# A change to a kernel

A Trainium2 kernel in raw Bass. Each change is traced through the code before it is run; then its result is given, and at the end why.

## The inputs

From the reference program:

~~~python
D_MODEL = 1024
BATCH = 1
SEQ = 512
DEPTH = 1
CTX_LEN = 256
GRID_W = 64
N_HEADS = 8
HEAD_DIM = 64
D_ATT = N_HEADS * HEAD_DIM
WIN_ROWS_MAX = 8
WIN_COLS = 16
D_CONV = 512
CONV_WIDTH = 31
N_GROUPS = 4
EXPERTS_PER_GROUP = 8
N_EXPERTS = N_GROUPS * EXPERTS_PER_GROUP
TOP_K_IN_GROUP = 2
D_EXPERT = 512
MOE_BLOCK = 128
NORM_EPS = 1e-6
NEG_INF = -1e30
Q0 = 0
K0 = Q0 + D_ATT
V0 = K0 + D_ATT
GLU0 = V0 + D_ATT
GA0 = GLU0 + 2 * D_CONV
GB0 = GA0 + D_MODEL
D_IN = GB0 + D_MODEL
MIX_WIDTH = D_MODEL
POOL_WIDTH = MIX_WIDTH // 2
POOL_WINDOWS = (2, 4, 8, 16)
N_POOL_GROUPS = len(POOL_WINDOWS)
POOL_GROUP_WIDTH = POOL_WIDTH // N_POOL_GROUPS
ATTN_WIDTH = MIX_WIDTH - POOL_WIDTH
N_HEADS_2 = ATTN_WIDTH // HEAD_DIM
IN_WIDTH = POOL_WIDTH + 3 * ATTN_WIDTH + N_HEADS_2
D_FF = 4 * D_MODEL
BLOCK_Q = 128
LN_EPS = 1e-5
NEG_INF_2 = -1e30
ALPHA = float((2.0 * DEPTH) ** 0.25)
BETA = float((8.0 * DEPTH) ** -0.25)
_drawn_inputs = setup_inputs
def setup_inputs(seed=0):
    out = dict(first_inputs(seed))
    for name, value in second_inputs(seed + 1).items():
        if name != "x":
            out[name + "_2"] = value
    return out
def setup_inputs(seed=0):
    import zlib
    import numpy as np
    out = dict(_drawn_inputs(seed))
    spreads = {}
    factors = {'ctx': 2.951,
     'b_mod': 4.598,
     'norm_mix': 8.0,
     'rpb': 8.0,
     'conv_b': 8.0,
     'conv_ln_g': 8.0,
     'conv_ln_b': 8.0,
     'norm_ffn': 3.773,
     'b_router_group': 8.0,
     'b_router_expert': 8.0,
     'final_norm': 2.734,
     'b_f_2': 64.0,
     'pool_scale_2': 3.064,
     'ln2_b_2': 2.667}
    for name, (base, spread) in spreads.items():
        noise = np.random.default_rng([zlib.crc32(name.encode()), seed]).standard_normal(out[name].shape)
        drawn = base * np.exp(spread * noise) if base else spread * noise
        out[name] = __import__('jax').numpy.asarray(drawn.astype(out[name].dtype))
    for name, factor in factors.items():
        out[name] = (out[name] * factor).astype(out[name].dtype)
    return out
~~~

## The kernel

This version passes the check below. Parts that the changes do not touch are left out, as marked.

~~~python
from contextlib import ExitStack
import concourse.bass as bass
from concourse import mybir
F32 = mybir.dt.float32
F32R = mybir.dt.float32r
I32 = mybir.dt.int32
U32 = mybir.dt.uint32
ALU = mybir.AluOpType
ACT = mybir.ActivationFunctionType
AX = mybir.AxisListType
P = 128
D = 1024
SEQ = 512
CTX = 256
KC = D // P
TC = SEQ // P
HEADS = 8
# ... lines 18 to 24 left out
RAW = 6
SPLIT = 4
# ... lines 27 to 35 left out
def mixer_stage(nc, cst, x_mid, mod_col, cols, flex, g_hi, g_lo, vals, kq, route, w, dram, sems, kept_sems,
                expert_landed):
    used = []
    with ExitStack() as ctx:
        def sb(name, shape, dt=F32):
            return ctx.enter_context(nc.sbuf_tensor("mixer_" + name, shape, dt))
        def sem(name):
            used.append(sems.enter_context(nc.semaphore("mixer_" + name)))
            return used[-1]
        def kept_sem(name):
            return kept_sems.enter_context(nc.semaphore("mixer_" + name))
        bank = [ctx.enter_context(nc.psum_tensor(f"mixer_bank{i}", [P, 512], F32)) for i in range(8)]
        ident, ones = cst["ident"], cst["ones"]
        raw = [sb(f"raw{i}", [P, 2048]) for i in range(2)]
        w_hi = [sb(f"w_hi{i}", [P, 2048], F32R) for i in range(2)]
        w_lo = [sb(f"w_lo{i}", [P, 2048], F32R) for i in range(2)]
# ... lines 52 to 145 left out
        c_landed = [sem(f"c_landed{i}") for i in range(2)]
# ... lines 147 to 153 left out
        raw_landed = [sem(f"raw_landed{i}") for i in range(2)]
# ... lines 155 to 174 left out
        hi_done = sem("hi_done")
        lo_done = sem("lo_done")
# ... lines 177 to 250 left out
        def _(sp):
            sp.dma_start(cols[:], w["cols"]).then_inc(cols_landed, 16)
            sp.dma_start(c_wide[:], w["c_wide"][:, 0:D]).then_inc(c_landed[0], 16)
# ... lines 254 to 259 left out
            def early_split(u):
                sp.dma_start(as_k8(raw[u][:]), w_in[:, :, SPLITS[u][1]:SPLITS[u][1] + 256]).then_inc(raw_landed[u], 16)
            early_unit(0)
            sp.wait_ge(cols_landed, 16)
            sp.dma_start(x_mid[:, 0:4, :], x_tc[:, 0:4, :]).then_inc(xt_landed[0], 16)
            sp.wait_ge(c_landed[0], 16)
            sp.dma_start(x_mid[:, 4:8, :], x_tc[:, 4:8, :]).then_inc(xt_landed[1], 16)
# ... lines 267 to 274 left out
            sp.wait_ge(raw_landed[0], 16)
# ... lines 276 to 280 left out
            sp.wait_ge(raw_landed[1], 16)
# ... lines 282 to 286 left out
            sp.dma_start(cctx_wide, w["c_wide"][:, D:2 * D]).then_inc(c_landed[1], 16)
            sp.wait_ge(early_landed[3], 16)
            sp.dma_start(ctx_t, c_t).then_inc(ct_landed, 16)
            for r, (kind, idx) in enumerate(RING):
# ... lines 291 to 293 left out
                if before == "split":
                    sp.wait_ge(lo_done, b_idx + 1)
                else:
                    sp.wait_ge(late_done, 2 * (b_idx - 7))
                if kind == "mod":
                    sp.dma_start(raw[r % 2][:].rearrange("p (f k) -> p f k", f=2), w_mod_t[idx])\
                      .then_inc(raw_landed[r % 2], 16)
# ... lines 301 to 306 left out
                sp.dma_start(dst, src).then_inc(raw_landed[r % 2], 16)
# ... lines 308 to 349 left out
        def _(act):
# ... lines 351 to 353 left out
            act.wait_ge(c_landed[0], 16)
            act.activation(c_wide[:], c_wide[:], ACT.Silu).then_inc(silu_ready, 1)
            for c in range(KC):
                act.wait_ge(xt_landed[c // 4], 16)
                act.activation(sq_lat[:, c, :], x_mid[:, c, :], ACT.Square).then_inc(xsq_ready, 1)
            def high(s):
# ... lines 360 to 362 left out
                act.wait_ge(raw_landed[r % 2], 16 * (r // 2 + 1))
                act.activation(w_hi[s % 2][:], raw[r % 2][:], ACT.Copy).then_inc(hi_done, 1)
            act.wait_ge(xvar_ready, 1)
            act.activation(rs_col[:], rs_col[:], ACT.Sqrt).then_inc(xstd_ready, 1)
            def h_pair(p):
                act.wait_ge(s1_ready, p + 1)
                for c in (2 * p, 2 * p + 1):
# ... lines 370 to 372 left out
                    act.activation(tmp[c % 2], x_mid[:, c, :], ACT.Identity, scale=s1[:, c:c + 1],
                                   bias=mod_col[:, c:c + 1]).then_inc(tmp_ready, 1)
                    act.wait_ge(tmp_ready, c + 1)
                    act.activation(h_hi[:, c, :], tmp[c % 2], ACT.Copy).then_inc(hhi_done, 1)
# ... lines 377 to 385 left out
            act.wait_ge(c_landed[1], 16)
# ... lines 387 to 426 left out
            def turned_even(n):
# ... lines 428 to 432 left out
                act.activation(turned(n, 0), bank[2][:], ACT.Copy).then_inc(pt_even, 1)
            def att_high(pair):
# ... lines 435 to 437 left out
                act.activation(g_hi[:, pair, :], bank[5][:], ACT.Copy).then_inc(athi_done, 1)
# ... lines 439 to 478 left out
            def merged_high(c):
                act.wait_ge(m_done, c + 1)
                act.activation(h_hi[:, c, :], m[:, c, :], ACT.Copy).then_inc(mhi_done, 1)
            def residual(c):
                act.wait_ge(read_dve, reads_upto("dve", first_tile[22] + c))
                if c < KC - 1:
                    act.activation(xs[:, c, :], x_mid[:, c, :], ACT.Identity, scale=s2[:, c:c + 1]).then_inc(xs_done, 1)
                if c >= 3:
                    act.wait_ge(rsum_done, c - 2)
                act.activation(sq_new[c % 2] if c else sq_sum, x_mid[:, c, :], ACT.Square).then_inc(rsq_done, 1)
# ... lines 489 to 503 left out
        def _(dve):
# ... lines 505 to 519 left out
            def low(s):
                r = ring_pos["split", s]
                dve.wait_ge(hi_done, s + 1)
                dve.tensor_tensor(w_lo[s % 2][:], raw[r % 2][:], w_hi[s % 2][:].bitcast(F32), ALU.subtract)\
                    .then_inc(lo_done, 1)
# ... lines 525 to 541 left out
            def x_normed(c):
                dve.tensor_tensor(x_mid[:, c, :], x_mid[:, c, :], bank[4][:], ALU.mult).then_inc(xn_done, 1)
# ... lines 544 to 603 left out
            def ctx_low(c):
                dve.wait_ge(hhi_done, c + 1)
                dve.scalar_tensor_tensor(out=gc_lo[:, c - KC, :], in0=tmp[c % 2][:, 0:CTX],
                                         scalar=mod_ctx[:, c - KC:c - KC + 1], in1=gc_hi[:, c - KC, :].bitcast(F32),
                                         op0=ALU.add, op1=ALU.subtract).then_inc(hlo_done, 1)
# ... lines 609 to 699 left out
            def late_unit(u):
                r = ring_pos["mod", u]
                dve.wait_ge(raw_landed[r % 2], 16 * (r // 2 + 1))
# ... lines 703 to 749 left out
            for c in range(4):
                dve.wait_ge(cvhi_done, c + 1)
                dve.tensor_tensor(by_columns(g_lo[:, 4 + c, :]), by_rows(y_conv[:, c, :]),
                                  by_columns(g_hi[:, 4 + c, :].bitcast(F32)), ALU.subtract).then_inc(cvlo_done, 1)
# ... lines 754 to 813 left out
            dve.tensor_scalar(xs[:, KC - 1, :], x_mid[:, KC - 1, :], s2[:, KC - 1:KC], None, ALU.mult).then_inc(xs_last, 1)
# ... lines 815 to 823 left out
        def _(pe):
# ... lines 825 to 870 left out
            def unit(s):
                name = names[s]
                pe.wait_ge(lo_done, s + 1)
                if s == 18:
                    pe.wait_ge(atlo_done, 4)
                if s == 20:
                    pe.wait_ge(cvlo_done, 4)
                for t in range(first_tile[s], first_tile[s + 1]):
                    k = t - first_tile[s]
                    bank_free(t)
                    dst = bank[bank_no(t)]
                    if name in ("k", "v") and k == 2:
                        pe.wait_ge(hlo_done, 2 * KC)
                    if name == "k" and k == 2:
                        for c in range(KC):
                            feature_chunk(dst[:, 0:256], s, 0, gc_hi, gc_lo, c)
                        for c in range(KC):
                            ins = feature_chunk(dst[:, 256:512], s, 1, gc_hi, gc_lo, c)
                    elif name == "v":
                        values_of_tokens(dst[:, 0:256], s, 2 * k)
                        ins = values_of_tokens(dst[:, 256:512], s, 2 * k + 1)
                    elif name in ("att", "conv"):
                        ins = half_features(dst[:], s, k, 0 if name == "att" else 4)
                    else:
                        for c in range(KC):
                            if s == 22 and k == 0:
                                pe.wait_ge(mlo_done, c + 1)
                            ins = feature_chunk(dst[:], s, k, h_hi, h_lo, c)
                            if s == NS - 1 and k == 1 and c in (3, 6):
                                router(KC - 3 if c == 3 else KC - 2)
                    ins.then_inc(acc_ready, 1)
                    if s == 22 and k == 0:
                        pe.wait_ge(shift_ready, 1)
                        pe.wait_ge(read_act, reads_upto("act", LAST0 - 1))
                        pe.matmul(bank[6][:, 0:36], ones[:], shift_sum, start=True, stop=True).then_inc(offset_ready, 1)
                    if s > 22 and (s, k) != (NS - 1, 1):
                        router(2 * (s - 22) + k - 2)
# ... lines 908 to 913 left out
            def first_tiles(chunks, tiles):
                pe.wait_ge(lo_done, TILES[tiles[-1]][0] + 1)
# ... lines 916 to 940 left out
            def fill(first, last):
                for f in range(first, last):
                    t, c = GATE0 + f // 8, f % 8
                    s, k = TILES[t]
                    if c == 0:
                        bank_free(t)
                        if k == 0:
                            pe.wait_ge(lo_done, s + 1)
# ... lines 949 to 1019 left out
            for s in range(18, NS):
                unit(s)
            for part, (sem_of, count, src) in enumerate(((rsum_done, KC - 2, sq_sum), (rsq_done, KC, sq_new[1]))):
                pe.wait_ge(sem_of, count)
                for t in range(TC):
                    ins = pe.matmul(bank[5][:, t:t + 1], src[:, 128 * t:128 * t + 128], ones[:, 0:1],
                                    start=(part == 0 and t == 0), stop=(part == 1 and t == TC - 1))
# ... lines 1027 to 1033 stand in the diff
        def sem(name):
            return sems.enter_context(nc.semaphore("moe_" + name))
        bank = [ctx.enter_context(nc.psum_tensor(f"moe_bank{i}", [P, 512], F32)) for i in range(8)]
        ident, ones = cst["ident"], cst["ones"]
        gates = cst["gates"]
        raw = [t[:, 2048 * i:2048 * i + 2048] for t in (vals, kq) for i in range(2)]
        w_hi = [sb(f"expert_hi{i}", [P, 2048], F32R) for i in range(SPLIT)]
        w_lo = [sb(f"expert_lo{i}", [P, 2048], F32R) for i in range(SPLIT)]
        pool0 = work
# ... lines 1043 to 1047 left out
        raw = raw + [pool0[:, 6144:8192], shared[:]]
# ... lines 1049 to 1054 left out
        logits, r_std = route["logits"], route["r_std"]
# ... lines 1056 to 1069 left out
        upto = kq[:, 4096:4352].rearrange("p (e g) -> p e g", g=8)
        ranks = kq[:, 4352:4608].rearrange("p (e g) -> p e g", g=8)
# ... lines 1072 to 1075 left out
        firsts = kq[:, 4608:4864].rearrange("p (e g) -> p e g", g=8)
# ... lines 1077 to 1124 left out
        hi_done = sem("expert_hi_done")
        lo_done = sem("expert_lo_done")
# ... lines 1127 to 1137 left out
        scattered = [sem(f"scattered{i}") for i in range(2)]
# ... lines 1139 to 1141 left out
        def unit(i, s, j):
            return 4 + 12 * i + 6 * s + j
        def unit_slot(s, j):
            return (4 + 6 * s + j) % RAW, (4 + 6 * s + j) % SPLIT
        def unit_landed(i, s, j):
            return 16 * (12 // RAW * i + (4 + 6 * s + j) // RAW + 1)
        block = ctx.enter_context(nc.Block())
        @block.sync
        def _(sp):
            sp.dma_start(shift[:], dram["shift"].rearrange("o (p c) -> p (o c)", p=P)).then_inc(shift_landed, 16)
            def expert_unit(u, slot, src, e, h):
                if u is not None:
                    sp.wait_ge(lo_done, u + 1)
                sp.dma_start(raw[slot], src[slice(e, e + 1) if isinstance(e, int) else bass.ds(e, 1), h])\
                  .then_inc(raw_landed[slot], 16)
            for t in range(TC):
                sp.wait_ge(xst_evac, 2 * t + 2)
                sp.dma_start(dram["h2"][t * 128:(t + 1) * 128, :], h2_rows[:, t, :]).then_inc(h2_stored, 16)
            for n in range(2):
                expert_unit(None, 4 + n, wg, 1, n)
            for n in range(2, 4):
                expert_unit(4 + n, (4 + n) % RAW, wu, 1, n % 2)
            def block_units(i, s, here, later):
                for h in range(2):
                    expert_unit(unit(i, s, 4 + h), unit_slot(s, 4 + h)[0], wd, here, h)
                for j, src in enumerate((wg, wg, wu, wu)):
                    expert_unit(unit(i, s + 1, j), unit_slot(s + 1, j)[0], src, later, j % 2)
# ... lines 1169 to 1176 left out
                    later = sp.value_load(exp_i[0:1, bass.ds(2 * i + s + 2, 1)], min_val=0, max_val=31)
                    block_units(i, s, here, later)
            here = sp.value_load(exp_i[0:1, bass.ds(2 * last, 1)], min_val=0, max_val=31)
            later = sp.value_load(exp_i[0:1, bass.ds(2 * last + 1, 1)], min_val=0, max_val=31)
            for h in range(2):
# ... lines 1182 to 1187 stand in the diff
            def step(ins):
                n[0] += 1
                ins.then_inc(pool_step, 1)
                pool.wait_ge(pool_step, n[0])
            def numbers(out, pattern, base, by_partition):
# ... lines 1193 to 1200 left out
            numbers(row_code[:].rearrange("p (t k) -> p t k", k=2), [[128, TC], [SEQ, 2]], -2048, 1)
            step(pool.memset(not_first, 1.0))
            pool.memset(not_first[:, :, 0:1], 0.0).then_inc(tables_ready, 1)
            last_token, last_row = pool.to_reg(SEQ - 1), pool.to_reg(2 * SEQ - 1)
            def gather_rows(s, tokens):
                pool.indirect_dma_start(out=x_rows[s], out_offset=None, in_=dram["h2"][:, :],
                                        in_offset=bass.IndirectOffsetOnAxis(ap=tokens, axis=0),
                                        bounds_check=last_token, oob_is_err=False).then_inc(gathered[s], 16)
            for s in range(2):
                pool.dma_start(dram["mark"][s], iota_row[0:1, :]).then_inc(scattered[s], 16)
# ... lines 1211 to 1216 left out
            for s in past_sems:
                pool.sem_clear(s)
            def turns(i):
                for s in range(2):
# ... lines 1221 to 1229 left out
                    pool.indirect_dma_start(out=dram["y"][:, :],
                                            out_offset=bass.IndirectOffsetOnAxis(ap=row_col[s][:, 0:1], axis=0),
                                            in_=y_rows[s], in_offset=None,
                                            bounds_check=last_row, oob_is_err=False).then_inc(scattered[s], 16)
# ... lines 1234 to 1239 left out
            for s in range(2):
# ... lines 1241 to 1244 left out
                pool.indirect_dma_start(out=dram["y"][:, :],
                                        out_offset=bass.IndirectOffsetOnAxis(ap=row_col[s][:, 0:1], axis=0),
                                        in_=y_rows[s], in_offset=None,
                                        bounds_check=last_row, oob_is_err=False).then_inc(scattered[s], 16)
            for s in range(2):
                pool.wait_ge(scattered[s], 16 * last + 32)
# ... lines 1251 to 1253 left out
        def _(act_e):
            act_e.activation(ones_r[:], ones[:], ACT.Copy)
            act_e.wait_ge(below_ready, 1)
            act_e.activation(below_r[:], below[:], ACT.Copy).then_inc(copies_ready, 1)
# ... lines 1258 to 1262 left out
            def split_hi(i, s, j):
                r, q = unit_slot(s, j)
                act_e.wait_ge(raw_landed[r], unit_landed(i, s, j))
                act_e.wait_ge(unit_used, unit(i, s, j) + 1)
                act_e.activation(w_hi[q][:], raw[r], ACT.Copy).then_inc(hi_done, 1)
# ... lines 1268 to 1272 left out
            def first_hi(n):
                act_e.wait_ge(raw_landed[n], 16)
                act_e.wait_ge(unit_used, n + 1)
                act_e.activation(w_hi[n][:], raw[n], ACT.Copy).then_inc(hi_done, 1)
# ... lines 1277 to 1294 left out
            def turns(i):
                for s in range(2):
                    b = 2 * i + s
                    split_hi(i, s, 4)
                    act_e.wait_ge(unit_used, SPLIT + unit(i, s, 1) + 1)
# ... lines 1300 to 1302 left out
                    act_e.activation(a_hi[s][:], bank[5][:], ACT.Copy).then_inc(ahi_done, 1)
# ... lines 1304 to 1308 left out
                    act_e.wait_ge(unit_used, SPLIT + unit(i, s, 5) + 1)
                    act_e.wait_ge(scattered[s], 16 * i + 16)
                    act_e.activation(y_rows[s][:, 0:512], bank[6][:], ACT.Copy)
                    act_e.activation(y_rows[s][:, 512:1024], bank[7][:], ACT.Copy).then_inc(y_s, 1)
# ... lines 1313 to 1320 left out
            act_e.wait_ge(unit_used, SPLIT + unit(last, 0, 1) + 1)
# ... lines 1322 to 1324 left out
            act_e.activation(a_hi[0][:], bank[5][:], ACT.Copy).then_inc(ahi_done, 1)
# ... lines 1326 to 1328 left out
            act_e.wait_ge(unit_used, SPLIT + unit(last, 0, 5) + 1)
            act_e.wait_ge(scattered[0], 16 * last + 16)
            act_e.activation(y_rows[0][:, 0:512], bank[6][:], ACT.Copy)
            act_e.activation(y_rows[0][:, 512:1024], bank[7][:], ACT.Copy).then_inc(y_s, 1)
            act_e.wait_ge(at_ready, 2 * last + 2)
            act_e.activation(a_hi[1][:], bank[5][:], ACT.Copy).then_inc(ahi_done, 1)
            act_e.wait_ge(unit_used, SPLIT + unit(last, 1, 1) + 1)
            act_e.wait_ge(scattered[1], 16 * last + 16)
            act_e.activation(y_rows[1][:, 0:512], bank[6][:], ACT.Copy)
            act_e.activation(y_rows[1][:, 512:1024], bank[7][:], ACT.Copy).then_inc(y_s, 1)
        @block.vector
        def _(dve):
# ... lines 1341 to 1346 left out
            dve.sem_inc(lo_done, RAW)
# ... lines 1348 to 1386 left out
            dve.tensor_tensor(e2[:], emax[:, :, 1:2].rearrange("p t o -> p (t o)"),
                              emax[:, :, 0:1].rearrange("p t o -> p (t o)"), ALU.subtract).then_inc(gd_ready, 1)
# ... lines 1389 to 1442 left out
            def split_lo(i, s, j):
                r, q = unit_slot(s, j)
                dve.wait_ge(hi_done, unit(i, s, j) + 1)
                dve.tensor_tensor(w_lo[q][:], raw[r], w_hi[q][:].bitcast(F32), ALU.subtract)\
                   .then_inc(lo_done, 1)
# ... lines 1448 to 1455 left out
            def first_lo(n):
                dve.wait_ge(hi_done, n + 1)
                dve.tensor_tensor(w_lo[n][:], raw[n], w_hi[n][:].bitcast(F32), ALU.subtract)\
                   .then_inc(lo_done, 1)
            def gated(s, b, used):
                dve.wait_ge(silu_done, b + 1)
                dve.wait_ge(unit_used, used)
                dve.tensor_tensor(act[s], bank[4][:], silu_g[s], ALU.mult).then_inc(act_done, 1)
            def act_low(s, b):
                dve.wait_ge(ahi_done, b + 1)
                dve.tensor_tensor(a_lo[s][:], bank[5][:].rearrange("p (c t) -> p c t", c=4),
                                  a_hi[s][:].bitcast(F32), ALU.subtract).then_inc(alo_done, 1)
# ... lines 1468 to 1510 left out
        def _(pe):
# ... lines 1512 to 1548 left out
            def transpose_x(s, turn):
                pe.wait_ge(gathered[s], 16 * turn + 16)
                rows = x_rows[s].rearrange("p (q c) -> p c q", c=KC)
# ... lines 1552 to 1563 left out
            for h in range(2):
                pe.wait_ge(lo_done, RAW + h + 1)
                gate_like(bank[2][:], 0, h, h).then_inc(unit_used, 1)
            transpose_x(1, 0)
            for h in range(2):
                pe.wait_ge(lo_done, RAW + 2 + h + 1)
# ... lines 1570 to 1576 left out
            def turns(i, once=None):
                for s in range(2):
                    b = 2 * i + s
                    pe.wait_ge(xlo_done, b + 2)
                    for h in range(2):
                        _, q = unit_slot(s, h)
                        pe.wait_ge(lo_done, RAW + unit(i, s, h) + 1)
# ... lines 1584 to 1589 left out
                    for h in range(2):
                        _, q = unit_slot(s, 2 + h)
                        pe.wait_ge(lo_done, RAW + unit(i, s, 2 + h) + 1)
# ... lines 1593 to 1597 left out
                    for h in range(2):
                        _, q = unit_slot(s, 4 + h)
                        pe.wait_ge(lo_done, RAW + unit(i, s, 4 + h) + 1)
# ... lines 1601 to 1609 left out
            for h in range(2):
                pe.wait_ge(lo_done, RAW + unit(last, 0, h) + 1)
                gate_like(bank[3][:], 1, unit_slot(0, h)[1], h).then_inc(unit_used, 1)
            transpose_act(0, 2 * last)
            for h in range(2):
                pe.wait_ge(lo_done, RAW + unit(last, 0, 2 + h) + 1)
# ... lines 1616 to 1618 left out
            for h in range(2):
                pe.wait_ge(lo_done, RAW + unit(last, 0, 4 + h) + 1)
                down_like(0, unit_slot(0, 4 + h)[1], h).then_inc(unit_used, 1)
            transpose_act(1, 2 * last + 1)
            pe.wait_ge(alo_done, 2 * last + 2)
            pe.wait_ge(y_s, 2 * last + 2)
# ... lines 1625 to 1631 stand in the diff
            return ctx.enter_context(nc.sbuf_tensor("second_" + name, shape, dt))
        def sem(name):
            used.append(ctx.enter_context(nc.semaphore("second_" + name)))
            return used[-1]
        bank = [ctx.enter_context(nc.psum_tensor(f"second_bank{i}", [P, 512], F32)) for i in range(8)]
        ident, ones, gates = cst["ident"], cst["ones"], cst["gates"]
        RAWC, SPC = 4, 2
        raw = [sb(f"c_raw{i}", [P, KC, 256]) for i in range(RAWC)]
        w_hi = [sb(f"c_hi{i}", [P, KC, 256], F32R) for i in range(SPC)]
# ... lines 1641 to 1649 stand in the diff
        q_t = tile(0, 2048).rearrange("p (c t) -> p c t", c=4)
        k_t = tile(2048, 2048).rearrange("p (c t) -> p c t", c=4)
        v_t = tile(4096, 2048).rearrange("p (t d) -> p t d", t=TC)
        u_t = tile(6144, 2048).rearrange("p (c t) -> p c t", c=4)
        cum = tile(8192, 512)
# ... lines 1655 to 1659 left out
        forget = [g_rows[:, 4096 * (h % 2) + 2048 + 512 * (h // 2):4096 * (h % 2) + 2560 + 512 * (h // 2)]
                  for h in range(HEADS)]
# ... lines 1662 to 1665 left out
        rstd = sb("c_rstd", [P, SEQ])
        w_forget = sb("w_forget", [P, KC, HEADS])
        wf_hi = sb("wf_hi", [P, KC, HEADS], F32R)
        wf_lo = sb("wf_lo", [P, KC, HEADS], F32R)
        r_col = sb("r_col", [P, TC])
# ... lines 1671 to 1678 stand in the diff
        N_IT = 16
        m_max = sb("m_max", [P, 2 * N_IT])
        m_all = sb("m_all", [P, 2 * N_IT])
# ... lines 1682 to 1688 stand in the diff
        tables = sem("c_tables")
        dve_step = sem("c_dve_step")
        pool_step = sem("c_pool_step")
        act_step = sem("c_act_step")
        f0_ready = sem("f0_ready")
# ... lines 1694 to 1702 left out
        sum_ready = sem("c_sum_ready")
        ssq_ready = sem("c_ssq_ready")
        var_ready = sem("c_var_ready")
        std_ready = sem("c_std_ready")
# ... lines 1707 to 1713 stand in the diff
        acc_used = sem("c_acc_used")
        cf_stored = sem("cf_stored")
        forget_landed = sem("forget_landed")
        fl_ready = sem("fl_ready")
# ... lines 1718 to 1751 left out
        w_in = w["w_in_2"][0].rearrange("(k p) n -> p k n", p=P)
# ... lines 1753 to 1755 left out
        NIN, NOUT = 8, 4
        FIRST = NIN + NOUT
# ... lines 1758 to 1776 left out
        def loop_unit(g, j):
            return FIRST + 8 * g + j
        def loop_landed(g, j):
            return 16 * (FIRST // RAWC + 2 * g + j // RAWC + 1)
        def added(turn, c):
            return (mix_used, KC + c + 1) if turn == 0 else (down_used, 28 + c + 1)
        def as_k4(t):
            return t[:].rearrange("p k n -> p (k n)").rearrange("p (k n) -> p k n", k=4)
# ... lines 1785 to 1796 stand in the diff
                    a = COLUMN[kind] + 256 * half
                    sp.dma_start(raw[n % RAWC][:], w_in[:, :, a:a + 256]).then_inc(raw_landed[n % RAWC], 16)
                else:
                    a, k = 512 * ((n - NIN) % 2), 4 * ((n - NIN) // 2)
                    sp.dma_start(as_k4(raw[n % RAWC]), w_out[:, k:k + 4, a:a + 512])\
                      .then_inc(raw_landed[n % RAWC], 16)
            with sp.Fori(0, 4) as g:
                for j in range(8):
                    sp.wait_ge(lo_done, loop_unit(g, j) + 1)
                    src = w_up[:, :, bass.ds(1024 * g + 256 * j, 256)] if j < 4 else \
                        w_down[bass.ds(g, 1), :, :, 256 * (j - 4):256 * (j - 4) + 256]
                    sp.dma_start(raw[j % RAWC][:], src).then_inc(raw_landed[j % RAWC], 16)
# ... lines 1809 to 1813 left out
        def _(pool):
# ... lines 1815 to 1830 left out
            pool.dma_start(dram["cf"][0], z[:]).then_inc(cf_stored, 16)
            pool.wait_ge(cf_stored, 16)
            for e in range(2):
                pool.dma_start(g_rows[:, 4096 * e + 2048:4096 * e + 4096].rearrange("p (h t) -> p h t", h=4),
                               dram["cf"][:, e:HEADS:2, :].to_broadcast([P, 4, SEQ])).then_inc(forget_landed, 16)
            pool.wait_ge(forget_landed, 32)
        @block.scalar
        def _(act):
            def split_hi(landed, slot):
                act.wait_ge(raw_landed[slot % RAWC], landed)
                act.activation(w_hi[slot % SPC][:], raw[slot % RAWC][:], ACT.Copy).then_inc(hi_done, 1)
            def first_hi(n):
# ... lines 1843 to 1855 stand in the diff
                   .then_inc(xhi_done, 1)
                act.activation(sq[:, c, :], x[:, c, :], ACT.Square).then_inc(sq_ready, 1)
            first_hi(1)
            first_hi(2)
            act.wait_ge(var_ready, 1)
            act.activation(rstd[:], rstd[:], ACT.Sqrt).then_inc(std_ready, 1)
            first_hi(3)
            act.wait_ge(az_ready, 1)
            act.activation(az, az, ACT.Exp, scale=-1.0).then_inc(act_step, 1)
            act.wait_ge(act_step, 1)
            act.activation(az, az, ACT.Ln, bias=1.0).then_inc(ln_ready, 1)
            for n in range(4, WOVEN // 2 + 2):
                first_hi(n)
            for g in range(4):
                act.wait_ge(py_ready, g + 1)
                act.activation(g_hi[:, g, :], bank[4 + g % 2][:], ACT.Identity,
                               scale=vec["pool_scale"][:, g:g + 1]).then_inc(ghi_done, 1)
# ... lines 1873 to 1879 left out
            def turned_even(n):
# ... lines 1881 to 1884 left out
                act.activation(pt_t[0][:, 0:m], bank[2][:, 0:m], ACT.Copy).then_inc(pt_even, 1)
            def att_high(pair):
                act.wait_ge(at_ready, pair + 1)
                act.activation(g_hi[:, 4 + pair, :], bank[5][:], ACT.Copy).then_inc(ghi_done, 1)
            for n in range(N_IT + 2):
# ... lines 1890 to 1895 left out
                for u in splits_after(n):
                    first_hi(u)
# ... lines 1898 to 1901 left out
            def norm_part(turn, gain, offset):
# ... lines 1903 to 1914 left out
                for c in range(KC):
# ... lines 1916 to 1918 left out
                    if turn == 0:
                        act.wait_ge(x_ready, c + 1)
                        act.activation(x_hi[:, c, :], x[:, c, :], ACT.Copy).then_inc(xhi_done, 1)
            norm_part(0, vec["ln1_g"], vec["ln1_b"])
            def group(g, first):
                for j in range(8):
# ... lines 1925 to 1930 left out
                    for k in range(2):
                        if 1 <= j <= 4:
# ... lines 1933 to 1937 left out
                            act.activation(g_hi[:, t, :], relu_t[k], ACT.Square).then_inc(hidhi_done, 1)
# ... lines 1939 to 1941 left out
            norm_part(1, vec["ln2_g"], vec["ln2_b"])
        @block.vector
        def _(dve):
# ... lines 1945 to 1948 left out
                dve.wait_ge(dve_step, n_step[0])
            def split_lo(n, slot):
                dve.wait_ge(hi_done, n + 1)
                dve.tensor_tensor(w_lo[slot % SPC][:], raw[slot % RAWC][:], w_hi[slot % SPC][:].bitcast(F32),
                                  ALU.subtract).then_inc(lo_done, 1)
# ... lines 1954 to 1966 stand in the diff
                   .then_inc(pair_ready, 1)
            def x_low(n):
                c = n % KC
                dve.wait_ge(xhi_done, n + 1)
                dve.tensor_tensor(x_lo[:, c, :], x[:, c, :], x_hi[:, c, :].bitcast(F32), ALU.subtract)\
                   .then_inc(xlo_done, 1)
            for c in range(KC + 1):
                if c < KC:
                    dve.wait_ge(ft_ready, c + 1)
                    dve.scalar_tensor_tensor(out=x[:, c, :], in0=bank[c][:], scalar=mod_col[:, 40 + c:41 + c],
                                             in1=x[:, c, :], op0=ALU.mult, op1=ALU.add).then_inc(xf_ready, 1)
                if c:
                    dve.wait_ge(xhi_done, c)
                    dve.scalar_tensor_tensor(out=x_lo[:, c - 1, :], in0=x[:, c - 1, :],
                                             scalar=vec["final_norm"][:, c - 1:c],
                                             in1=x_hi[:, c - 1, :].bitcast(F32), op0=ALU.mult, op1=ALU.subtract)\
                       .then_inc(xlo_done, 1)
            split_lo(1, 1)
# ... lines 1985 to 1990 left out
            split_lo(2, 2)
# ... lines 1992 to 2014 left out
            split_lo(3, 3)
            dve.wait_ge(fl_ready, 1)
            dve.wait_ge(side_landed, 32)
            step(dve.tensor_tensor(z[:], bank[4][0:HEADS, :], rstd[0:HEADS, :], ALU.mult))
# ... lines 2019 to 2034 left out
            def forget_sums():
# ... lines 2036 to 2040 left out
                dve.tensor_scalar(z[:], cf, -1.0, None, ALU.mult).then_inc(cf_ready, 1)
# ... lines 2042 to 2096 left out
            def att_low(pair):
                dve.wait_ge(ghi_done, 4 + pair + 1)
                dve.tensor_tensor(g_lo[:, 4 + pair, :], bank[5][:], g_hi[:, 4 + pair, :].bitcast(F32),
                                  ALU.subtract).then_inc(glo_done, 1)
# ... lines 2101 to 2136 left out
            def statistics(turn, c):
                if c in (1, 3):
                    x_pair(turn, c // 2)
                elif c == 4:
# ... lines 2141 to 2143 left out
                    for q in range(5):
                        dve.tensor_tensor(x[:, q, :], x[:, q, :], shift_t, ALU.subtract).then_inc(cent_ready, 1)
# ... lines 2146 to 2157 left out
            def norm_part(turn):
# ... lines 2159 to 2163 left out
                dve.scalar_tensor_tensor(out=rstd[:], in0=(bank[5], bank[1])[turn][:], scalar=1.0 / D, in1=mean_sq,
                                         op0=ALU.mult, op1=ALU.subtract).then_inc(var_ready, 1)
# ... lines 2166 to 2168 left out
                for c in range(KC + 2):
                    if c < KC:
                        dve.tensor_tensor(x[:, c, :], x[:, c, :], rstd[:], ALU.mult).then_inc(scaled, 1)
                    if 1 <= c <= KC:
                        dve.wait_ge(scaled, KC * turn + c)
                        dve.tensor_tensor(x[:, c - 1, :], x[:, c - 1, :], mean_t, ALU.subtract).then_inc(u_ready, 1)
# ... lines 2175 to 2218 left out
        def _(pe):
# ... lines 2220 to 2286 left out
            for n in range(WOVEN // 2):
                pe.wait_ge(lo_done, RAWC + n + 1)
# ... lines 2289 to 2325 left out
            def fill(first, last):
                for f in range(first, last):
                    t, at, of = step_tile(f)
                    if at == 0:
                        bank_free(t)
                        pe.wait_ge(lo_done, RAWC + unit_of(t) + 1)
# ... lines 2332 to 2390 left out
            for t in range(TAIL0, TAIL0 + KC):
                if t % 4 == 0:
                    pe.wait_ge(lo_done, RAWC + unit_of(t) + 1)
# ... lines 2394 to 2402 left out
            def group(g, last=False):
                for j in range(8):
                    pe.wait_ge(lo_done, RAWC + loop_unit(g, j) + 1)
# ... lines 2406 to 2413 left out
                    if j == 4:
                        for k in range(2):
                            pe.wait_ge(down_used, 8 * g + k + 1)
                            by_features(bank[4 + k][:], j % SPC, k, g_hi, g_lo,
                                        lambda c: (hidlo_done, 8 * g + c + 1), range(6))
                        for k in range(2):
                            by_features(bank[4 + k][:], j % SPC, k, g_hi, g_lo,
                                        lambda c: (hidlo_done, 8 * g + c + 1), range(6, KC)).then_inc(down_ready, 1)
                        continue
                    for k in range(2):
# ... lines 2424 to 2428 left out
                        else:
                            pe.wait_ge(down_used, 8 * g + t + 1)
                            by_features(bank[4 + t % 4][:], j % SPC, k, g_hi, g_lo).then_inc(down_ready, 1)
# ... lines 2432 to 2437 left out
INPUTS = ["w_mod", "w_in", "w_att_out", "w_conv_out", "w_o", "w_exp_gate", "w_exp_up", "w_exp_down", "w_in_2",
          "b_f_2", "pool_w_2", "w_out_2", "w_mlp1_2", "w_mlp2_2"]
def build_program(nc, w, out):
    with ExitStack() as ctx:
        def sb(name, shape):
            return ctx.enter_context(nc.sbuf_tensor(name, shape, F32))
        cst = {"ident": sb("ident", [P, P]), "ones": sb("ones", [P, P]), "gates": sb("gates", [P, TC, 2])}
        x_mid = sb("x_mid", [P, KC, SEQ])
        mod_col = sb("mod_col", [P, 48])
        cols = sb("cols", [P, 260])
        vec = {"norm_ffn": cols[:, 68:76], "final_norm": cols[:, 76:84], "pool_scale": cols[:, 84:88],
               "ln1_g": cols[:, 88:96], "ln1_b": cols[:, 96:104], "ln2_g": cols[:, 104:112],
               "ln2_b": cols[:, 112:120]}
        route = {"logits": sb("logits", [P, TC * 36])[:].rearrange("p (t e) -> p t e", t=TC),
                 "r_std": sb("r_std", [P, TC])[:], "s2": sb("s2", [P, KC])[:]}
        with nc.sbuf_tensor("work", [P, 8192], F32) as work:
            pass
        g_hi = ctx.enter_context(nc.sbuf_tensor("g_hi", [P, KC, SEQ], F32R))
        g_lo = ctx.enter_context(nc.sbuf_tensor("g_lo", [P, KC, SEQ], F32R))
        dram = {"h2": nc.dram_tensor("h2_rows_dram", [SEQ, D], F32),
                "cf": nc.dram_tensor("forget_dram", [1, HEADS, SEQ], F32),
# ... lines 2459 to 2473 stand in the diff
def bias_table(rpb):
    import numpy as np
    out = np.full((16, 8, HEADS, 3, 32, 8), NEG, np.float32)
    for kind, (q0, k0) in enumerate(((0, 0), (16, 8), (48, 32))):
        for cq in range(16):
# ... lines 2479 to 2485 left out
    return out.reshape(P, HEADS * 3 * 256)
def kernel(**inputs):
# ... lines 2488 to 2493 left out
    given["x_tc"] = given["x_t"].reshape(D, 8, GRID).transpose(0, 2, 1).reshape(D, SEQ)
    given["ctx_t"] = np.asarray(inputs["ctx"])[0].T
# ... lines 2496 to 2511 left out
    out = nc.dram_tensor("out_dram", (D, SEQ), F32, kind="ExternalOutput").ap()
    build_program(nc, args, out)
    r = run_bass_kernel_spmd(nc, [arrays], core_ids=[0])
    return np.ascontiguousarray(r.results[0]["out_dram"].T).reshape(1, SEQ, D)
~~~

## The check

Each version is built for the chip and then run in the instruction-level simulator with its race detector on. The run must end, and the outputs must be finite and agree with the reference within bounds. A version can fail by a data race, a semaphore race, a deadlock, NaN or inf, wrong values, a read of memory that it has not written, or a refusal by the build. The simulator fills memory that was never written with NaN and refuses most reads of bytes that still belong to an earlier tile.

## Change 1, to the kernel above

~~~diff
--- before.py
+++ after.py
@@ -1027,7 +1027,7 @@
             ins.then_inc(rssq_ready, 1)
             router(KC - 1).then_inc(rlogits_ready, 1)
     return used
-def moe_stage(nc, cst, work, vals, kq, raw_landed, route, w, dram, sems, past_sems):
+def moe_stage(nc, cst, work, vals, kq, raw_landed, route, w, dram, sems, past_sems, y_landed, in_landed):
     with ExitStack() as ctx:
         def sb(name, shape, dt=F32):
             return ctx.enter_context(nc.sbuf_tensor("moe_" + name, shape, dt))
@@ -1182,6 +1182,16 @@
                 expert_unit(unit(last, 0, 4 + h), unit_slot(0, 4 + h)[0], wd, here, h)
             for h in range(2):
                 expert_unit(unit(last, 1, h), unit_slot(1, h)[0], wd, later, h)
+            sp.wait_ge(lo_done, RAW + unit(last, 1, 0) + 1)
+            sp.dma_start(raw[4].rearrange("p (k n) -> p k n", k=KC),
+                         w["w_in_2"][0].rearrange("(k p) n -> p k n", p=P)[:, :, 0:256]).then_inc(in_landed, 16)
+            sp.wait_ge(lo_done, RAW + unit(last, 1, 1) + 1)
+            for s in range(2):
+                sp.wait_ge(scattered[s], 16 * last + 32)
+            for t in range(TC):
+                for k, rows in enumerate((vals, kq)):
+                    sp.dma_start(rows[:, 1024 * t:1024 * t + 1024],
+                                 dram["y"][SEQ * k + 128 * t:SEQ * k + 128 * t + 128, :]).then_inc(y_landed[t], 16)
         @block.gpsimd
         def _(pool):
             n = [0]
@@ -1625,7 +1635,7 @@
             for h in range(2):
                 pe.wait_ge(lo_done, RAW + unit(last, 1, h) + 1)
                 down_like(1, unit_slot(1, h)[1], h).then_inc(unit_used, 1)
-def second_stage(nc, cst, x, mod_col, vec, g_rows, g_hi, g_lo, w, dram, out):
+def second_stage(nc, cst, x, mod_col, vec, g_rows, g_hi, g_lo, vals, kq, y_landed, in_landed, w, dram, out):
     used = []
     with ExitStack() as ctx:
         def sb(name, shape, dt=F32):
@@ -1641,9 +1651,9 @@
         w_lo = [sb(f"c_lo{i}", [P, KC, 256], F32R) for i in range(SPC)]
         x_hi = sb("cx_hi", [P, KC, SEQ], F32R)
         x_lo = sb("cx_lo", [P, KC, SEQ], F32R)
-        work = sb("c_work", [P, 12288])
+        thirds = (vals, kq, sb("c_work", [P, 4096]))
         def tile(a, n):
-            return work[:, a:a + n]
+            return thirds[a // 4096][:, a % 4096:a % 4096 + n]
         f_rows = tile(0, 4096).rearrange("p (t d) -> p t d", t=TC)
         y1_rows = tile(4096, 4096).rearrange("p (t d) -> p t d", t=TC)
         sq = tile(8192, 4096).rearrange("p (c t) -> p c t", c=KC)
@@ -1671,8 +1681,8 @@
         w_pool = tile(11264, 512).rearrange("p (g d) -> p g d", g=4)
         b_forget = sb("b_forget", [HEADS, 1])
         z = sb("z", [HEADS, SEQ])
-        az = work[0:HEADS, 8192:8704]
-        cf = work[0:HEADS, 11776:12288]
+        az = tile(8192, 512)[0:HEADS, :]
+        cf = tile(11776, 512)[0:HEADS, :]
         cq = sb("cq", [P, TC, HEADS])
         causal = sb("causal", [P, P])
         inv_count = sb("inv_count", [P, 16])
@@ -1682,7 +1692,6 @@
         m_bias = sb("m_bias", [P, 2 * N_IT])
         r_sum = sb("r_sum", [P, 2 * N_IT])
         r_inv = sb("r_inv", [P, 2 * N_IT])
-        y_landed = [sem(f"y_landed{t}") for t in range(TC)]
         pair_ready = sem("pair_ready")
         side_landed = sem("side_landed")
         pool_landed = sem("pool_landed")
@@ -1707,7 +1716,8 @@
         x_ready = sem("cx_ready")
         xhi_done = sem("cxhi_done")
         xlo_done = sem("cxlo_done")
-        raw_landed = [sem(f"c_landed{i}") for i in range(RAWC)]
+        raw_landed = [in_landed] + [sem(f"c_landed{i}") for i in range(1, RAWC)]
+        first_raw = g_rows[:, 6144:8192].rearrange("p (k n) -> p k n", k=KC)
         hi_done = sem("c_hi_done")
         lo_done = sem("c_lo_done")
         acc_ready = sem("c_acc_ready")
@@ -1785,12 +1795,8 @@
         block = ctx.enter_context(nc.Block())
         @block.sync
         def _(sp):
-            for t in range(TC):
-                sp.dma_start(f_rows[:, t, :], dram["y"][t * 128:(t + 1) * 128, :]).then_inc(y_landed[t], 16)
-                sp.dma_start(y1_rows[:, t, :], dram["y"][SEQ + t * 128:SEQ + (t + 1) * 128, :])\
-                  .then_inc(y_landed[t], 16)
-            for n in range(FIRST):
-                if n >= RAWC:
+            for n in range(1, FIRST):
+                if n > RAWC:
                     sp.wait_ge(lo_done, n + 1)
                 if n < NIN:
                     kind, half = UNITS[n]
@@ -1843,13 +1849,14 @@
                 if n >= SPC:
                     act.wait_ge(acc_ready, tiles_upto(n - SPC + 1))
                 split_hi(16 * (n // RAWC + 1), n)
+            act.wait_ge(in_landed, 16)
+            act.activation(w_hi[0][:], first_raw, ACT.Copy).then_inc(hi_done, 1)
             for t in range(TC):
                 act.wait_ge(y_landed[t], 32)
                 act.activation(f_rows[:, t, :], f_rows[:, t, :], ACT.Identity, scale=gates[:, t, 0:1])\
                    .then_inc(f0_ready, 1)
             act.wait_ge(side_landed, 32)
             act.activation(wf_hi[:], w_forget[:], ACT.Copy).then_inc(wfhi_done, 1)
-            first_hi(0)
             for c in range(KC):
                 act.wait_ge(xf_ready, c + 1)
                 act.activation(x_hi[:, c, :], x[:, c, :], ACT.Identity, scale=vec["final_norm"][:, c:c + 1])\
@@ -1954,13 +1961,14 @@
             dve.sem_inc(lo_done, RAWC)
             dve.sem_inc(square_done, 2)
             dve.sem_inc(down_used, 4)
+            dve.wait_ge(hi_done, 1)
+            dve.tensor_tensor(w_lo[0][:], first_raw, w_hi[0][:].bitcast(F32), ALU.subtract).then_inc(lo_done, 1)
             for t in range(TC):
                 dve.wait_ge(f0_ready, t + 1)
                 dve.scalar_tensor_tensor(out=f_rows[:, t, :], in0=y1_rows[:, t, :], scalar=gates[:, t, 1:2],
                                          in1=f_rows[:, t, :], op0=ALU.mult, op1=ALU.add).then_inc(f_ready, 1)
             dve.wait_ge(wfhi_done, 1)
             dve.tensor_tensor(wf_lo[:], w_forget[:], wf_hi[:].bitcast(F32), ALU.subtract).then_inc(wflo_done, 1)
-            split_lo(0, 0)
             def square_pair(turn, p):
                 dve.wait_ge(sq_ready, KC * turn + 2 * p + 2)
                 dve.tensor_tensor(sq[:, 2 * p, :], sq[:, 2 * p, :], sq[:, 2 * p + 1, :], ALU.add)\
@@ -2459,15 +2467,17 @@
                 "mark": nc.dram_tensor("mark_dram", [2, 1, P], F32),
                 "shift": nc.dram_tensor("shift_dram", [1, D], F32),
                 "y": nc.dram_tensor("y_dram", [2 * SEQ, D], F32)}
+        vals = ctx.enter_context(nc.sbuf_tensor("vals", [P, 9 * SEQ], F32))
+        kq = ctx.enter_context(nc.sbuf_tensor("kq", [P, 5120], F32))
         moe_sems = ctx.enter_context(ExitStack())
+        y_landed = [moe_sems.enter_context(nc.semaphore(f"y_landed{t}")) for t in range(TC)]
+        in_landed = moe_sems.enter_context(nc.semaphore("in_landed"))
         with ExitStack() as two_stages:
-            vals = two_stages.enter_context(nc.sbuf_tensor("vals", [P, 9 * SEQ], F32))
-            kq = two_stages.enter_context(nc.sbuf_tensor("kq", [P, 5120], F32))
             landed = [moe_sems.enter_context(nc.semaphore(f"expert_landed{i}")) for i in range(RAW)]
             used = mixer_stage(nc, cst, x_mid, mod_col, cols, work, g_hi, g_lo, vals, kq, route, w, dram, two_stages,
                                moe_sems, landed)
-            moe_stage(nc, cst, work, vals, kq, landed, route, w, dram, moe_sems, used)
-        second_stage(nc, cst, x_mid, mod_col, vec, work, g_hi, g_lo, w, dram, out)
+            moe_stage(nc, cst, work, vals, kq, landed, route, w, dram, moe_sems, used, y_landed, in_landed)
+        second_stage(nc, cst, x_mid, mod_col, vec, work, g_hi, g_lo, vals, kq, y_landed, in_landed, w, dram, out)
 def columns(a):
     import numpy as np
     return np.ascontiguousarray(np.asarray(a).reshape(-1, P).T)
~~~

### Trace

1. Diff, in order.
- `moe_stage` gains `y_landed, in_landed`.
- The MoE sync queue gains a load of the first `w_in_2` unit into `raw[4]` (on `in_landed`), waits on `lo_done` and `scattered`, and eight loads of `dram["y"]` into `vals` and `kq` (on `y_landed[t]`).
- `second_stage` gains `vals, kq, y_landed, in_landed`; `c_work` shrinks from 12288 to 4096 columns and `tile` picks one of three tensors. `az` and `cf` go through `tile`.
- The local `y_landed` goes. `raw_landed[0]` becomes `in_landed`, and `first_raw` is `g_rows[:, 6144:8192]`.
- The second sync queue loses the y loads and unit 0, and the `lo_done` wait starts at `n > RAWC`.
- ScalarE and VectorE split unit 0 from `first_raw`, earlier in their queues.
- `build_program` moves `vals` and `kq` to the outer stack and makes five semaphores in `moe_sems`.

2. Is `raw[4]` free when unit 0 is loaded? `raw + [pool0[:, 6144:8192], shared[:]]` makes slot 4 `work[:, 6144:8192]`. `unit_slot(1, 0)` is (4+6)%6 = 4, and `unit(last, 1, 1)` uses slot 5. `lo_done` starts at RAW, so RAW + unit(last,1,0) + 1 means that unit's VectorE subtraction is complete. That subtraction waited on `hi_done`, so the ScalarE read is also over. No later expert unit is loaded into slot 4. Free.

3. Are the y destinations free? Slots 0..3 are `vals[:, 0:4096]` and `kq[:, 0:4096]`. The wait RAW + unit(last,1,1) + 1 is for the final unit, so every split is past. The columns written are 1024t to 1024t+1023 for t = 0..3, at most 4095. The tables in `kq[:, 4096:]` are not touched.

4. Is `dram["y"]` complete? Each `scattered[s]` gets 16 from `mark`, 16 from each of `last` turns, and 16 at the tail: 16·last + 32, exactly the wait. That total needs every scatter. `y_landed[t]` has two DMAs and is waited at 32, also a full total, so it does not matter which lands first. `f_rows` is `vals` and `y1_rows` is `kq`, matching k = 0 and k = 1.

5. Do the tile slices stay within a third? Printed ones: 0+4096, 4096+4096, 8192+4096; 0+2048; 2048+2048; 4096+2048; 6144+2048; 8192+512; 11264+512; 11776+512. None crosses a multiple of 4096. Some tile lines (1655 to 1659, 1662 to 1665) are left out.

6. Space in the second stage, bytes per partition. Persistent: 512+512+32+16384+192+1040+576+16+32 = 19296; `g_hi` and `g_lo` 32768, reaching 52064; `vals` 18432 and `kq` 20480, reaching 90976. Stage: `raw` 32768, `w_hi` and `w_lo` 32768, `x_hi` and `x_lo` 32768, `c_work` 16384, reaching 205664. Small ones: `rstd` 2048, forget weights 768, `r_col` 16, `b_forget` 4, `z` 2048, `cq` 128, `causal` 512, `inv_count` 64, five of 128 = 640, giving 211892. The Trainium skill's SBUF page leaves about 208 KiB. The printed tensors fit with about 900 bytes to spare; an `sb` in the left-out lines could use that up. Possible, not shown.

7. Does anything overwrite `first_raw` before it is read? `work` is released before `g_hi` and `g_lo` are made, which have its exact total size, so the range probably coincides with `g_lo[:, 4:8, :]`. The printed writers there are `att_low` and the forget DMA for e = 1. The forget DMA follows `cf_stored`, which follows the store of `z`, written far down the VectorE queue after the new subtraction; `att_low` is later still. VectorE is a strict FIFO. ScalarE's read precedes `hi_done`, which VectorE awaits. No early overwrite is printed.

8. Does the sync queue's guard on `raw` still hold? Formerly n = 4 waited `lo_done >= 5`, that is RAWC plus unit 0. Now n = 1, 2, 3, 4 have no wait. `raw[0]` holds no unit 0, because that lives in `first_raw`; so n = 4 may write `raw[0]`. For n = 5 the wait is 6, RAWC + units 0 and 1, so unit 1 has left `raw[1]`. The memory guard is right.

9. The removed wait also ordered the semaphore, so the landing counts need a separate test. Unit 0: `.then_inc(in_landed, 16)` in the MoE block. Unit 4: n % RAWC = 0, `.then_inc(raw_landed[n % RAWC], 16)`, and `raw_landed = [in_landed] + ...`, so again `in_landed`. The reader of unit 0 is `act.wait_ge(in_landed, 16)`; that of unit 4 is `split_hi(16 * (n // RAWC + 1), n)`, i.e. 32. Is unit 4 issued only after unit 0 has landed?

10. Sync queue order: unit 0 is issued; `lo_done` wait; two `scattered` waits; eight y loads issued; the block ends; units 1, 2, 3, 4 issued. None of these waits is on `in_landed`, and none follows from unit 0's data. `lo_done` and `scattered` concern expert units and scatters. The first wait that depends on unit 0 is n = 5's `lo_done >= 6`, after unit 4 has gone out.

11. Could queue order supply the missing order? The Trainium skill's DMA page says completion is not FIFO per issuing engine: each of up to 16 engines adds its own share, and with two DMAs in flight on one semaphore a wait can pass before the earlier one has fully landed. So `in_landed >= 16` can be met by, say, 15 shares of unit 0 and one of unit 4. `c_landed` 1 to 3 do not have this: their second users, n = 5, 6, 7, wait for the prior split.

12. Could the block's end supply it? The blocks join engines; no printed line makes the join wait for an outstanding DMA. The MoE Pool queue waits on `scattered` explicitly before its end, and the expert prefetch from the mixer is consumed in the MoE block through its own landing semaphores. In practice unit 0 will long have landed behind the scatters, so values would probably be right, but nothing orders it.

13. Remaining points. The unit 0 column range 0:256 depends on `UNITS` and `COLUMN`, left out. The new VectorE subtraction waits `hi_done >= 1`, the first ScalarE split, and increments `lo_done` to RAWC + 1, which PE's n = 0 wait expects. `first_hi(1)` and `split_lo(1, 1)` continue the count at 2. No cycle appears: ScalarE's first wait needs only a DMA already issued. The five semaphores are made beside the mixer's, so clearing `past_sems` does not touch them.

14. Ranking. Space (step 6) is only possible. The shared landing semaphore is present on every schedule as an unordered pair of increments: with n = 4 unguarded, the wait at 16 can be met by either DMA. The bytes of `first_raw` would be exposed by the same fault, but the wait itself is the first thing that is ambiguous. The forecast is a semaphore race on `in_landed`.

Verdict before the run: it fails with a semaphore race (chance of passing: 17 in 100).

### Result

The version failed with a semaphore race.

~~~text
SemaphoreRace: SP (I-6503) increments semaphore 104:in_landed from 16 to 32 and is not ordered after Activation (I-6630)'s wait for it >= 16, which can be met by SP (I-4167) (incremented it to 16) and also by this update: on hardware the wait may pass after either.
~~~

## Trying a fix

Step 10 found it: SP (I-4167) is unit 0's load in the MoE block, SP (I-6503) is unit 4's, and Activation (I-6630) is the wait for `in_landed` >= 16. The guard `if n > RAWC:` set it off; unit 4 must go out after that wait, which `lo_done` >= 5 supplies.

~~~diff
--- before.py
+++ after.py
@@ -1797,5 +1797,5 @@
         def _(sp):
             for n in range(1, FIRST):
-                if n > RAWC:
+                if n >= RAWC:
                     sp.wait_ge(lo_done, n + 1)
                 if n < NIN:
~~~

At n = 4 the queue waits for `lo_done` >= 5, RAWC plus unit 0's subtraction. That follows `hi_done` >= 1, hence ScalarE's wait on `in_landed`. No cycle arises, since unit 0's load is already issued, and no count or space changes. The run had passed the build, so step 6's space doubt falls away. What remains is a fault later in the second stage, such as one in a left-out use of `first_raw`'s bytes; none is printed. Chance of passing: 84 in 100.

The patched version passed the check.

The run confirms that the race is gone and that the check finds no later fault; the patched version was not run on a chip. The patch cures the fault and keeps the early loads. It gives up only that unit 4 could be issued before unit 0 is split. "unit 4 must go out after that wait" is too strict: after unit 0's landing also suffices, so `sp.wait_ge(in_landed, 16)` before unit 4, or a semaphore of unit 0's own, would serve.

## Why change 1 failed

An increment that a wait did not count is safe when it is ordered after the wait or after the increments that the wait counted; unit 4's load had neither order. The rule is the race detector's, and the Trainium skill's DMA page gives the chip's reason: shares of a later DMA can fill the count early. Before the change, `if n >= RAWC:` protected these lines. A chip could split partly stale weights.

The trace in hindsight. Steps 9 and 10 decided it and hold. Step 8 rightly found the bytes of `raw[0]` free, so the lost wait mattered for the count alone. The result bears out step 12 in that the block's end supplied no such order. The patched version keeps the same buffers, so step 6's doubt about space closes for the build: 211892 bytes of printed tensors against about 208 KiB. Step 12's "will long have landed" is a guess about timing that no run shows. Step 7 leaned on left-out lines for when the store of `z` is issued, and the column range in step 13 was left open; the patched version's pass settles both for the check.

To carry over. When a load moves to another buffer but keeps sharing a landing semaphore with a later load, check that the later one is still ordered after the earlier one's landing or its reader's wait; a free destination does not make the shared count safe.
